# A change to a kernel

A Trainium2 kernel in raw Bass. Each change is traced through the code before it is run; then its result is given, and at the end why.

## The inputs

From the reference program:

~~~python
D_MODEL = 1024
BATCH = 1
SEQ = 512
DEPTH = 2
GRID_W = 64
CTX_LEN = 256
N_MOD = 9
D_FF = 2752
EPS = 1e-6
ATTN_HEADS = 4
Q_LORA = 256
KV_LORA = 128
NOPE_DIM = 128
ROPE_DIM = 64
AXIS_FREQS = ROPE_DIM // 4
V_DIM = 128
ATTN_WIDTH = ATTN_HEADS * V_DIM
ROPE_BASE = 10000.0
SM_SCALE = (NOPE_DIM + ROPE_DIM) ** -0.5
Q_BLOCK = 128
MLSTM_HEADS = 4
MLSTM_DH = 128
MLSTM_WIDTH = MLSTM_HEADS * MLSTM_DH
MLSTM_CHUNK = 64
CONV_K = 3
N_GATES = 4 * MLSTM_HEADS
IN_SIZES = (Q_LORA, KV_LORA, ROPE_DIM, 2 * MLSTM_WIDTH, MLSTM_WIDTH, MLSTM_WIDTH, N_GATES)
D_IN = Q_LORA + KV_LORA + ROPE_DIM + 4 * MLSTM_WIDTH + N_GATES
MIX_WIDTH = ATTN_WIDTH + MLSTM_WIDTH
kernel_name = 'hybrid_mla_mlstm_dit_block'
_drawn_inputs = setup_inputs
def setup_inputs(seed: int = 0) -> dict:
    key = jax.random.key(seed)
    ks = jax.random.split(key, 26)
    f32 = jnp.float32
    L, D = DEPTH, D_MODEL
    def nrm(k, shape, fan):
        return jax.random.normal(k, shape, f32) * (fan ** -0.5)
    def gain(k, shape):
        return 1.0 + 0.05 * jax.random.normal(k, shape, f32)
    i_bias = 0.1 * jax.random.normal(ks[20], (L, 2, MLSTM_HEADS), f32)
    f_bias = jnp.linspace(3.0, 6.0, MLSTM_HEADS, dtype=f32) + 0.1 * jax.random.normal(ks[21], (L, 2, MLSTM_HEADS), f32)
    return {
        'x': jax.random.normal(ks[0], (BATCH, SEQ, D), f32),
        'c': jax.random.normal(ks[1], (BATCH, D), f32),
        'ctx': jax.random.normal(ks[2], (BATCH, CTX_LEN, D), f32),
        'c_ctx': jax.random.normal(ks[3], (D,), f32),
        'w_mod': 0.5 * nrm(ks[4], (L, D, N_MOD * D), D),
        'b_mod': 0.02 * jax.random.normal(ks[5], (L, N_MOD * D), f32),
        'norm_pre': gain(ks[6], (L, 3, D)),
        'norm_post': gain(ks[7], (L, 3, D)),
        'ffn_w_gate': nrm(ks[8], (L, 2, D, D_FF), D),
        'ffn_w_up': nrm(ks[9], (L, 2, D, D_FF), D),
        'ffn_w_down': nrm(ks[10], (L, 2, D_FF, D), D_FF),
        'w_in': nrm(ks[11], (L, D, D_IN), D),
        'q_norm': gain(ks[12], (L, Q_LORA)),
        'w_uq': nrm(ks[13], (L, Q_LORA, ATTN_HEADS * (NOPE_DIM + ROPE_DIM)), Q_LORA),
        'kv_norm': gain(ks[14], (L, KV_LORA)),
        'w_ukv': nrm(ks[15], (L, KV_LORA, ATTN_HEADS * (NOPE_DIM + V_DIM)), KV_LORA),
        'attn_out_norm': gain(ks[16], (L, ATTN_WIDTH)),
        'conv_w': nrm(ks[17], (L, CONV_K, 2 * MLSTM_WIDTH), CONV_K),
        'conv_b': 0.02 * jax.random.normal(ks[18], (L, 2 * MLSTM_WIDTH), f32),
        'gate_b': jnp.stack([i_bias, f_bias], axis=2).reshape(L, 4, MLSTM_HEADS),
        'mlstm_norm': gain(ks[19], (L, MLSTM_WIDTH)),
        'w_out': nrm(ks[22], (L, MIX_WIDTH, D), MIX_WIDTH),
    }
def setup_inputs(seed=0):
    import zlib
    import numpy as np
    out = dict(_drawn_inputs(seed))
    spreads = {}
    factors = {'q_norm': 8.0,
     'kv_norm': 3.548,
     'attn_out_norm': 3.681,
     'conv_b': 8.0,
     'mlstm_norm': 3.385}
    for name, (base, spread) in spreads.items():
        noise = np.random.default_rng([zlib.crc32(name.encode()), seed]).standard_normal(out[name].shape)
        drawn = base * np.exp(spread * noise) if base else spread * noise
        out[name] = __import__('jax').numpy.asarray(drawn.astype(out[name].dtype))
    for name, factor in factors.items():
        out[name] = (out[name] * factor).astype(out[name].dtype)
    return out
~~~

## The kernel

This version passes the check below. Parts that the changes do not touch are left out, as marked.

~~~python
from contextlib import ExitStack
import functools
import numpy as np
import concourse.bass as bass
from concourse import mybir
F32 = mybir.dt.float32
F32R = mybir.dt.float32r
ALU = mybir.AluOpType
ACT = mybir.ActivationFunctionType
AX = mybir.AxisListType
P = 128
D = 1024
KD = D // P
# ... lines 14 to 17 left out
NTC = CTX // P
# ... lines 19 to 25 left out
QL, KVL, NOPE, ROPE, VD = 256, 128, 128, 64, 128
# ... lines 27 to 47 left out
RAW, CONV, MODR, MODR0 = 4, 2, 2, 6
HW = 384
# ... lines 50 to 68 left out
def constants():
# ... lines 70 to 72 left out
    half = ROPE // 4
# ... lines 74 to 106 left out
    return full_halves(l) if (sub, post) in ((0, 0), (0, 1), (1, 0)) else out_halves(l)
# ... lines 108 to 134 left out
def tile_units(t):
    for l in range(L):
        i = t - mix_tile0(l)
        if 0 <= i < MIX_TILES:
# ... lines 139 to 142 left out
            return {UKN_TILE: 2 * HEADS, UVA_TILE: NT, UQN_TILE: 2 * HEADS, UQR_TILE: 4}.get(i, 2)
# ... lines 144 to 168 left out
    before = strassen_tile(t - 2)
# ... lines 170 to 223 left out
        for sub in range(3):
# ... lines 225 to 229 left out
def split_by_pool(t):
    if t < CONV:
        return True
    for l in range(L):
        for sub in range(3):
            i = t - CONV - last_tile0(l, sub) - KD
            if 0 <= i < KD:
                return i in (1, 4, 5, 6, 7)
            i = t - CONV - first_tile0(l, sub)
# ... lines 239 to 244 left out
TAIL = {
    "DVE": [("mean", 1, 0), ("down", 0), ("post", 0, 0), ("down", 1), ("post", 0, 2), ("post", 0, 4), ("down", 2),
            ("post", 0, 6), ("down", 3), ("down", 4), ("mean", 0, 0), ("pre", 0, 0), ("down", 5), ("pre", 0, 2),
            ("down", 6), ("pre", 0, 4), ("down", 7), ("pre", 0, 6)],
    "ACT": [("mean", 1, 0), ("hi", 0), ("ysq", 0), ("hi", 1), ("xsq", 0, 0), ("xsq", 0, 2), ("ysq", 1), ("hi", 2),
            ("xsq", 0, 4), ("hi", 3), ("xsq", 0, 6), ("ysq", 2), ("ysq", 3), ("hi", 4), ("mean", 0, 0), ("ysq", 4),
            ("pre", 0, 0), ("hi", 5), ("ysq", 5), ("pre", 0, 2), ("hi", 6), ("ysq", 6), ("pre", 0, 4), ("ysq", 7),
            ("hi", 7), ("pre", 0, 6)],
    "POOL": [("ysq", 0), ("lo", 1), ("xsq", 0, 0), ("xsq", 0, 2), ("ysq", 1), ("xsq", 0, 4), ("xsq", 0, 6), ("ysq", 2),
             ("ysq", 3), ("lo", 4), ("ysq", 4), ("lo", 5), ("ysq", 5), ("lo", 6), ("ysq", 6), ("ysq", 7), ("lo", 7)],
    "PE": {(0, 6): ("mean", 1, 0), (1, 2): ("spread", 1, 0), (5, 3): ("mean", 0, 0), (5, 6): ("spread", 0, 0)},
}
LEAD = {
    "DVE": [("mean", 1, 1), ("post", 1, 0), ("post", 1, 2), ("post", 1, 4), ("head", 1), ("post", 1, 6), ("pair",),
            ("head", 2), ("mean", 0, 1)] + [("pre", 1, k) for k in PAIRS],
    "ACT": [("mean", 1, 1), ("head", 0), ("xsq", 1, 0), ("xsq", 1, 2), ("head", 1), ("xsq", 1, 4), ("xsq", 1, 6),
            ("head", 2), ("fore", 0), ("mean", 0, 1), ("first",), ("pre", 1, 0), ("head", 3), ("pre", 1, 2),
            ("pre", 1, 4), ("fore", 1), ("pre", 1, 6)],
    "POOL": [("head", 0)] + [("xsq", 1, k) for k in PAIRS[:3]] + [("fore", 0), ("head", 3), ("fore", 1)],
# ... lines 264 to 276 stand in the diff
MOD0_ORDER = [0, 2, 1, 3]
MOD0_BANK = [0, 1, 4, 5]
def turned(u): return (2 + u, 0) if u < 2 else (MOD0_BANK[u], P)
def tail_steps(l, sub, eng):
    if (l, sub) != (L - 1, 2):
# ... lines 282 to 284 left out
    last = [s for s in TAIL[eng] if s[0] not in ("pre", "xsq") and s[:2] != ("mean", 0)] + [("mean", 1, 1)]
# ... lines 286 to 295 left out
def norm_orders():
    sq, mean = {}, {}
    def walk(steps, prev, cur):
        for kind, *at in steps:
            if kind == "mean":
                mean[(prev if at[0] else cur) + tuple(at)] = len(mean)
            if kind == "ysq":
                sq[prev + (1, 1, at[0])] = len(sq)
            if kind == "xsq":
# ... lines 305 to 308 left out
        for sub in range(3):
            walk(lead_steps(l, sub, "ACT"), None if (l, sub) == (0, 0) else (l, sub - 1) if sub else (l - 1, 2),
                 (l, sub))
            for k in range(KD):
                sq[l, sub, 1, 0, k] = len(sq)
            walk(tail_steps(l, sub, "ACT"), (l, sub), after(l, sub))
# ... lines 315 to 328 stand in the diff
MOD_FREE = 8
UP, DOWN = 0, 1
MOD_AT = {
    (0, 0): {(0, UP): [2, 2, 2, 2, 0, 0], (0, DOWN): [0, 2, 2, 2, 2, 2, 2, 2], (1, UP): [2, 4, 2, 2, 2, 4, 2, 4, 2, 2],
             (1, DOWN): [2, 2, 0, 2, 2, 2, 2, 2], (2, UP): [2, 2, 2, 2, 2], (2, DOWN): [2, 2, 2, 2, 2, 2, 2, 0],
# ... lines 334 to 342 left out
def mod_pieces(l, j, g, phase, step):
    at = 0
    for f in range(2 * l + j + 1):
        plan = MOD_AT.get((f // 2, f % 2), {})
        for gg in range(len(GROUPS)):
            for ph in (UP, DOWN):
                for st, n in enumerate(plan.get((gg, ph), [])):
# ... lines 350 to 360 left out
ORDER = [[0, 1, 2, 3, 4, 5], [1, 0, 5, 4, 3, 2]]
# ... lines 362 to 364 left out
def place(d, c): return ORDER[d].index(c)
# ... lines 366 to 389 left out
def hybrid_backbone_kernel(nc, x, c, ctx_in, c_ctx, w_mod, b_mod, norm_pre, norm_post, ffn_w_gate, ffn_w_up,
# ... lines 391 to 393 left out
    with stack:
# ... lines 395 to 407 left out
        raw = sb("raw", [P, RAW, KD * P])
        wsp = sb("wsp", [P, CONV, 2, KD * P], F32R)
# ... lines 410 to 420 left out
        sq2, acc = [scr[:, n] for n in range(NSQ)], [scr[:, 4], scr[:, 5]]
        inv = sb("inv", [P, 2, 3])
        pair2 = [scr[:, 6], scr[:, 5]]
# ... lines 424 to 515 left out
        whi_done, wlo_done, unit_done = sem("whi_done"), sem("wlo_done"), sem("unit_done")
# ... lines 517 to 519 left out
        mod_step, mod_tr, mod_sum = sem("mod_step"), sem("mod_tr"), sem("mod_sum")
        acc_done, pair_done = sem("acc_done"), sem("pair_done")
        sq_done, stat_mm, std_done, inv_done, rstd_done = (
            sem(n) for n in ("sq_done", "stat_mm", "std_done", "inv_done", "rstd_done"))
# ... lines 524 to 576 left out
        def _(sp):
            def load_tile(t, slot, parts):
                sp.wait_ge(wlo_done, splits_before(t - RAW + 1) + RAW)
# ... lines 580 to 594 left out
            def cols_tile(slot, w, at, width=P, k=KD):
                dst = raw[:, slot].rearrange("p (k f) -> p k f", f=P)
# ... lines 597 to 599 left out
            def ffn(l, j):
                t0 = ffn_tile0(l, j)
                wg, wu, wd = ffn_w_gate[l, j], ffn_w_up[l, j], ffn_w_down[l, j]
                for n in range(2):
                    for b in range(2):
                        for wi, w in enumerate((wg, wu)):
                            if t0 >= CONV:
# ... lines 607 to 612 left out
                def half_chunk(t):
                    dst = raw[:, t % RAW].rearrange("p (k f) -> p k f", f=P)
# ... lines 615 to 617 left out
                def down(t, g, s):
# ... lines 619 to 623 left out
                    load_tile(t, at, [(raw[:, at, 0:(G - 1) * P].rearrange("p (k f) -> p k f", f=P),
                                       wd[0:(G - 1) * P].rearrange("(k p) f -> p k f", p=P)[:, :, cols]),
                                      (raw[0:HALF, at, (G - 1) * P:G * P], wd[FF - HALF:FF, cols])])
                    sp.dma_start(raw[HALF:P, at, (G - 1) * P:G * P], wd[FF - HALF:FF, cols]).then_inc(half_in[at], 16)
# ... lines 628 to 640 left out
            def mixer(l):
# ... lines 642 to 648 left out
                for n in range(2):
                    dst = raw[:, t % RAW].rearrange("p (k f) -> p k f", f=P)
# ... lines 651 to 661 left out
                def token_major(a):
                    for q in range(4):
                        dst = raw[:, t % RAW].rearrange("p (k f) -> p k f", f=MW)
# ... lines 665 to 670 left out
                for a in (0, NOPE):
                    dst = raw[:, t % RAW, 0:HEADS * P].rearrange("p (h f) -> p h f", f=P)
                    put([(dst[:, 2 * b:2 * b + 2], kv[:, 2 * b:2 * b + 2, a:a + P]) for b in range(2)])
                uq = w_uq[l].rearrange("(k p) (h c) -> p k h c", p=P, c=NOPE + ROPE)
                dst = raw[:, t % RAW, 0:2 * HEADS * ROPE].rearrange("p (k h f) -> p k h f", k=2, f=ROPE)
                put([(dst[:, k], uq[:, k, :, NOPE:NOPE + ROPE]) for k in range(2)])
                dst = raw[:, t % RAW].rearrange("p (k h f) -> p k h f", k=2, f=NOPE)
# ... lines 678 to 687 left out
                for n in range(2 * KD):
                    if n == RAW + CONV:
# ... lines 690 to 696 left out
                        for half, (a, width) in enumerate(out_halves(l)):
                            sp.dma_start(xT[:, :, a:a + width], spill[:, :, a:a + width]).then_inc(mx_back[half], 16)
# ... lines 699 to 720 left out
                at = slice(i % 2 * 512, (i % 2 + 1) * 512)
                sp.wait_ge(fin_out, i + 1)
                sp.dma_start(out[0, (2 + i // 2) * P:(3 + i // 2) * P, at], xtok[:, i // 2, at]).then_inc(o_out[1], 16)
            sp.wait_ge(o_out[0], 16 * 2)
            sp.wait_ge(o_out[1], 16 * 4)
# ... lines 726 to 732 stand in the diff
                pool.wait_ge(sq_done, SQ_AT[l, sub, post, n, k] + 1)
                if k > 1:
                    pool.wait_ge(acc_done, ADD_AT[l, sub, post, n, k - 1] + 1)
                pool.tensor_tensor(acc[post][:, 0:w], acc[post][:, 0:w], sq2[i % NSQ][:, 0:w], ALU.add
                                   ).then_inc(acc_done, 1)
            def next_lo(t, width=KD * P):
                if t + CONV < ALL_TILES and split_by_pool(t + 2):
                    cs, slot = t % 2, (t + 2) % RAW
                    pool.wait_ge(whi_done, splits_before(t + 2) + 1)
                    pool.wait_ge(wlo_done, splits_before(t + 2) + RAW)
                    at = slice(split_from(t + 2), width)
                    pool.tensor_tensor(wsp[:, cs, 1, at], raw[:, slot, at],
                                       wsp[:, cs, 0, at].bitcast(F32), ALU.subtract).then_inc(wlo_done, 1)
            def first_rows_lo(t):
                pool.wait_ge(fore_hi, fore_no(t) + 1)
                pool.tensor_tensor(wsp[:, t % 2, 1, 0:FORE], raw[:, t % RAW, 0:FORE],
                                   wsp[:, t % 2, 0, 0:FORE].bitcast(F32), ALU.subtract).then_inc(fore_lo, 1)
            def sums_of_inputs(l, j):
# ... lines 751 to 763 left out
                for k in range(h):
                    put(k, f1, late(0, k), low(0, k), ALU.subtract, 0)
                for k in range(h):
                    put(k, tS, late(1, k), low(1, k), ALU.subtract, 0)
                for k in range(h):
                    put(k, f1, f1[:, k, 0:w], tS[:, k, 0:w], ALU.add, 2)
                for k in range(h):
                    put(k, tS, late(0, h + k), late(0, k), ALU.subtract, 3)
                for k in range(h):
                    put(k, f2, late(1, h + k), late(1, k), ALU.subtract, 0)
# ... lines 774 to 779 left out
                for k in range(h):
                    put(k, f4, low(0, h + k), f2[:, k, 0:w], ALU.subtract, 8)
                for k in range(h):
                    put(k, f4, f4[:, k, 0:w], low(1, h + k), ALU.add, 9)
            def sums_of_weights(l, j, g):
# ... lines 785 to 787 left out
                for i in range(G):
                    tg, tu = t0 + 2 * i, t0 + 2 * i + 1
                    gate, up = raw[:, tg % RAW], raw[:, tu % RAW]
                    before = e0 + QUARTERS * (i - 1) + RAW
                    if i == 0:
                        pool.wait_ge(tlo_done, 4 * (2 * l + j + 1))
                        pool.wait_ge(wlo_done, splits_before(t0 - KD) + RAW)
                    pool.wait_ge(raw_in[tg % RAW], 32 * (tg // RAW + 1))
                    pool.wait_ge(raw_in[tu % RAW], 32 * (tu // RAW + 1))
                    if i > 0:
                        pool.wait_ge(wlo_done, before + 4)
                    pool.tensor_tensor(wsum[:, 0], up[:, 0:W], up[:, W:2 * W], ALU.add).then_inc(wsum_done, 1)
                    pool.wait_ge(wsum_done, s0 + 4 * i + 1)
                    if i > 0:
                        pool.wait_ge(wlo_done, before + 6)
                    pool.tensor_tensor(wsum[:, 1], wsum[:, 0], gate[:, 0:W], ALU.subtract).then_inc(wsum_done, 1)
                    if i > 0:
                        pool.wait_ge(wlo_done, before + 7)
                    pool.tensor_tensor(up[:, 0:W], gate[:, 0:W], up[:, 0:W], ALU.subtract).then_inc(wsum_done, 1)
                    pool.wait_ge(wsum_done, s0 + 4 * i + 2)
                    if i > 0:
                        pool.wait_ge(wlo_done, before + 9)
                    pool.tensor_tensor(wsum[:, 2], gate[:, W:2 * W], wsum[:, 1], ALU.subtract).then_inc(wsum_done, 1)
# ... lines 811 to 820 stand in the diff
                    if kind == "head":
                        next_lo(first_tile0(*cur) + at[0])
                    if kind == "fore":
                        first_rows_lo(first_tile0(*cur) + HEAD + 1 + at[0])
                    if kind == "ysq":
                        add(*prev, 1, 1, at[0])
                    if kind == "xsq":
# ... lines 828 to 880 left out
            def fin(l, h):
                pool.wait_ge(frec_done, NORMS * l + h + 1)
                for tt in o_tts(l):
                    k = h * NT + tt
                    v = otok[:, tt, h * MDH:(h + 1) * MDH]
                    pool.tensor_scalar(v, v, mv[:, k, 0:1], stat[:, 2, k:k + 1], ALU.subtract, ALU.mult
# ... lines 887 to 893 left out
            for l in range(L):
                for sub in range(3):
# ... lines 896 to 903 left out
                    steps(lead_steps(l, sub, "POOL"), prev, (l, sub))
# ... lines 905 to 908 left out
                    elif has_sevens(l, sub // 2):
# ... lines 910 to 914 left out
                    steps(tail_steps(l, sub, "POOL"), (l, sub), after(l, sub))
        @block.scalar
        def _(act):
# ... lines 918 to 922 left out
            def w_hi(t, used, width=KD * P):
# ... lines 924 to 929 left out
                act.activation(wsp[:, t % 2, 0, at], raw[:, t % RAW, at], ACT.Copy).then_inc(whi_done, 1)
            def first_rows_hi(t):
                act.wait_ge(raw_in[t % RAW], 32 * (t // RAW + 1))
                act.wait_ge(fore_used, fore_no(t) + 1)
                act.activation(wsp[:, t % 2, 0, 0:FORE], raw[:, t % RAW, 0:FORE], ACT.Copy).then_inc(fore_hi, 1)
            def operand_hi(t0, G, m):
# ... lines 936 to 938 left out
                gate, up = raw[:, tg % RAW], raw[:, tu % RAW]
# ... lines 940 to 945 left out
                act.activation(wsp[:, (t0 + z // 2) % 2, 0, z % 2 * W:(z % 2 + 1) * W], src, ACT.Copy).then_inc(whi_done, 1)
            def square(l, sub, post, n, k):
# ... lines 948 to 950 left out
                elif (l, sub) == (0, 0):
                    act.wait_ge(xev, KD * (n + 1))
                else:
                    act.wait_ge(x_done, KD * (post_event(l, sub, n) - 2) + k + 1)
                if k == 0:
                    last = [MEAN_AT[m] for m in MEANS if m[2] == post and MEAN_AT[m] < MEAN_AT[l, sub, post, n]]
                    if last:
# ... lines 958 to 973 stand in the diff
                        act.wait_ge(acc_done, i - NSQ + 1)
                    dst = sq2[i % NSQ]
                src = y_of(sub) if post else xT
                act.activation(dst[:, 0:w], src[:, k, a:a + w], ACT.Square).then_inc(sq_done, 1)
            def root(l, sub, post, n):
# ... lines 979 to 981 left out
                sums = ps[:, 6 + e % 2, HW:HW + nt]
                act.activation(sums, sums, ACT.Sqrt, bias=epsc).then_inc(std_done, 1)
# ... lines 984 to 990 left out
            def next_hi(t, width=KD * P):
                if t + CONV >= ALL_TILES:
# ... lines 993 to 999 left out
            def steps(which, prev, cur):
                for kind, *at in which:
                    if kind == "hi":
                        k = at[0]
                        next_hi(last_tile0(*prev) + KD + k, last_width(*prev) if k < KD - CONV else KD * P)
                    if kind == "head":
                        next_hi(first_tile0(*cur) + at[0])
                    if kind == "split":
                        for t in range(CONV):
                            w_hi(t, None)
                    if kind == "mean":
# ... lines 1011 to 1013 left out
                    if kind == "place":
# ... lines 1015 to 1021 left out
                    if kind == "gain":
                        a, w = halves_of(*prev, 1)[1]
                        y = yF[:, at[0], a:a + w]
                        act.wait_ge(sq_done, SQ_AT[prev + (1, 1, at[0])] + 1)
# ... lines 1026 to 1031 left out
                    if kind == "xsq":
                        for kk in (at[1], at[1] + 1):
                            square(*cur, 0, at[0], kk)
                    if kind == "pre":
                        for kk in (at[1], at[1] + 1):
                            high(*cur, at[0], kk)
            def first_out(l, sub):
# ... lines 1039 to 1047 left out
                act.wait_ge(acc_done, last_add(l, sub, 0, 1) + 1)
# ... lines 1049 to 1059 left out
            def ffn(l, j):
# ... lines 1061 to 1068 left out
                def gated(n, b):
                    t, q, w = t0 + HEAD * n + 2 * b, q0 + 2 * n + b, hv[n][1]
                    act.wait_ge(unit_done, units_before(t) + 1)
                    act.wait_ge(acc_done, last_add(l, 2 * j, 0, 1) + 1)
# ... lines 1073 to 1090 left out
                def chunk(t, q, k, half=False):
                    lo = OVER if half else 0
# ... lines 1093 to 1100 left out
                    if not half:
# ... lines 1102 to 1110 left out
                def seven(t0, G, i, g):
# ... lines 1112 to 1145 left out
                    if g == len(GROUPS) - 1 and i == OWN_SLOTS:
                        act.wait_ge(mod_sum, mods_after(l, j))
# ... lines 1148 to 1191 left out
            def mixer(l):
# ... lines 1193 to 1217 left out
                for i, (src, halves) in enumerate(((ckv, fh), (cq[:, 0], oh), (cq[:, 1], oh))):
                    for n, (a, w) in enumerate(halves):
# ... lines 1220 to 1224 left out
                        act.activation(sq2[n][:, 0:w], src[:, a:a + w], ACT.Square).then_inc(lsq_done, 1)
# ... lines 1226 to 1369 left out
                half = len(tts) // 2
# ... lines 1371 to 1422 left out
            def mod0_evac(u):
# ... lines 1424 to 1426 left out
                act.activation(macc[:, u % 2, 0:P], ps[:, MOD0_BANK[u], 0:P], ACT.Copy).then_inc(mod0_out, 1)
# ... lines 1428 to 1439 left out
        def _(dve):
# ... lines 1441 to 1445 left out
            def w_lo(t, width=KD * P):
                dve.wait_ge(whi_done, splits_before(t) + 1)
                if fore_no(t) is not None:
                    dve.wait_ge(fore_lo, fore_no(t) + 1)
                at = slice(split_from(t), width)
                dve.tensor_tensor(wsp[:, t % 2, 1, at], raw[:, t % RAW, at],
                                  wsp[:, t % 2, 0, at].bitcast(F32), ALU.subtract).then_inc(wlo_done, 1)
            def operand_lo(t0, G, m):
# ... lines 1454 to 1458 left out
                dve.wait_ge(whi_done, splits_before(t0) + m + 1)
                dve.tensor_tensor(wsp[:, (t0 + z // 2) % 2, 1, at], src, wsp[:, (t0 + z // 2) % 2, 0, at].bitcast(F32),
                                  ALU.subtract).then_inc(wlo_done, 1)
            def next_lo(t, width=KD * P):
# ... lines 1463 to 1469 left out
                if split_by_pool(t + 1):
                    dve.wait_ge(wlo_done, splits_before(t + 2) + RAW)
                w_lo(t + 2, width)
# ... lines 1473 to 1492 left out
            def mod_reduce(u, lm, ul):
# ... lines 1494 to 1497 left out
                ins.then_inc(mod_sum, 1)
            def columns(l, sub, i):
                m, b = modL[l], vecA[:, l]
                part = (1, 0, 2)[i]
                dve.wait_ge(mod_sum, l * MOD_UNITS + 6 * sub + 2 * (part + 1))
# ... lines 1503 to 1508 left out
                sums, bias = m[:, r, 0:nv], b[:, r].unsqueeze(2).broadcast_to([P, KD, nv])
                if part == 0:
                    link(dve.tensor_tensor(gcol[:, 1, :, 0:nv], sums, bias, ALU.add))
                    return
                link(dve.tensor_tensor(colt[:, :, 0:nv], sums, bias, ALU.add))
# ... lines 1514 to 1517 left out
            def first_columns(h):
                b, ks = vecA[:, 0], slice(h * KD // 2, (h + 1) * KD // 2)
                dve.wait_ge(mod_sum, 2 * (h + 1))
# ... lines 1521 to 1526 left out
            def next_columns(l, sub):
                columns(l, sub, 2)
                if has_next(after(l, sub)):
                    columns(*after(l, sub), 0)
                    columns(*after(l, sub), 1)
            def inv_root(l, sub, post, n):
                nt = halves_of(l, sub, post)[n][1] // P
                e = MEAN_AT[l, sub, post, n]
                dve.wait_ge(std_done, e + 1)
                dve.reciprocal(inv[:, e % 2, 0:nt], ps[:, 6 + e % 2, HW:HW + nt]).then_inc(inv_done, 1)
# ... lines 1537 to 1539 left out
            def pre(l, sub, n, k):
# ... lines 1541 to 1558 left out
                for kk in (k, k + 1):
                    dve.wait_ge(hhi_done, KD * p + kk + 1)
                    for s, sw, v in segments(a, w):
                        ins = dve.scalar_tensor_tensor(out=hn[:, 1, kk, s:s + sw], in0=tmp2[kk % 2][:, s - a:s - a + sw],
                                                       scalar=gcol[:, 1, kk, v:v + 1],
                                                       in1=hn[:, 0, kk, s:s + sw].bitcast(F32),
                                                       op0=ALU.add, op1=ALU.subtract)
                    ins.then_inc(hlo_done, 1)
            def post_norm(l, sub, n, k):
# ... lines 1568 to 1571 left out
                if k == 0:
                    if sub == 1:
                        dve.wait_ge(mx_back[n], 16 * (l + 1))
                    elif has_sevens(l, sub // 2):
# ... lines 1576 to 1602 left out
            def steps(which, prev, cur):
                for kind, *at in which:
                    if kind == "down":
                        k = at[0]
                        last_evac(*prev, 1, k, 4 + k % 2)
                        next_lo(last_tile0(*prev) + KD + k, last_width(*prev) if k < KD - CONV else KD * P)
                    if kind == "head":
                        next_lo(first_tile0(*cur) + at[0])
                    if kind == "pair":
                        w = halves_of(*cur, 0)[1][1]
                        dve.wait_ge(sq_done, SQ_AT[cur + (0, 1, KD - 1)] + 1)
                        dve.tensor_tensor(pair2[0][:, 0:w], pair2[0][:, 0:w], pair2[1][:, 0:w], ALU.add
                                          ).then_inc(pair_done, 1)
                    if kind == "mean":
# ... lines 1617 to 1624 stand in the diff
                        first_columns(*at)
                    if kind == "post":
                        post_norm(*prev, *at)
                    if kind == "pre":
                        pre(*cur, *at)
# ... lines 1630 to 1648 left out
            def ffn(l, j):
# ... lines 1650 to 1657 left out
                def active_low(q, b, kc, a, w, lo=0):
                    dve.wait_ge(ahi_done, q + 1)
                    low = aT[0:HALF, kc, 0, a:a + w] if lo else aT[:, kc, 1, a:a + w]
                    dve.tensor_tensor(low, af2[b][lo:P, 0:w], aT[lo:P, kc, 0, a:a + w].bitcast(F32), ALU.subtract
# ... lines 1662 to 1699 left out
                def input_lo(dst, hi, src, w, n):
                    dve.wait_ge(thi_done, 4 * (2 * l + j) + n)
                    dve.tensor_tensor(dst, src[:, :, 0:w], hi.bitcast(F32), ALU.subtract).then_inc(tlo_done, 1)
                def chunk(t, q, k, g, i, half=False):
                    if not half:
# ... lines 1705 to 1707 left out
                    if not half:
                        reduce_last()
                        mods(g, UP, 2 * i + 1)
                    up = units_before(t + 1) if not half else units_before(t)
                    for n, (a, w) in enumerate(hv):
                        activated(q + n, n, k, a, w, n if half else 2 + n, up + n + 1, OVER if half else 0)
                    if half:
# ... lines 1715 to 1717 left out
                def seven(t0, G, i, g):
# ... lines 1719 to 1722 left out
                    def low(m):
                        if m < QUARTERS * G:
                            operand_lo(t0, G, m)
                        elif m % QUARTERS == 1:
                            ahead(t0 + 2 * G - 2)
                        elif m % QUARTERS == 3:
# ... lines 1729 to 1732 left out
                    def active_lo(q, i, n, a):
                        dve.wait_ge(ahi_done, q + n + 1)
                        dve.tensor_tensor(aT[:, i, 1, a:a + w], af2[n][:, 0:w], aT[:, i, 0, a:a + w].bitcast(F32),
                                          ALU.subtract).then_inc(alo_done, 1)
# ... lines 1737 to 1801 left out
            def mixer(l):
# ... lines 1803 to 1857 left out
                def gate_rows():
# ... lines 1859 to 1863 left out
                    def less(dst, x, y):
                        dve.tensor_tensor(dst, x, y, ALU.subtract).then_inc(rsub_done, 1)
# ... lines 1866 to 1990 left out
                def mix_lo(n, k):
# ... lines 1992 to 1994 left out
                    dve.scalar_tensor_tensor(out=mixL[:, k, a:a + w], in0=ps[:, i % 4, 0:w],
                                             scalar=vecB[:, l, VB_AN + k:VB_AN + k + 1],
                                             in1=mixH[:, k, a:a + w].bitcast(F32),
                                             op0=ALU.mult, op1=ALU.subtract).then_inc(mlo_done, 1)
# ... lines 1999 to 2005 left out
                half = len(tts) // 2
                for h in range(MH):
# ... lines 2008 to 2013 left out
                    if h >= 2:
                        moments(h - 2, tts[:half])
# ... lines 2016 to 2020 left out
                    if h >= 2:
                        moments(h - 2, tts[half:])
# ... lines 2023 to 2073 left out
            dve.memset(zeroc, 0.0).then_inc(wlo_done, RAW)
# ... lines 2075 to 2085 left out
            def mod0_place(u):
                dve.wait_ge(mod_tr, u + 1)
                n, bank, at = 4 * MOD0_ORDER[u], *turned(u)
                dve.tensor_copy(modT[:, n:n + 4],
                                ps[:, bank, at:at + P].rearrange("p (a b) -> p a b", b=32)[:, :, 0:2]
                                ).then_inc(mod_sum, 1)
            rows_evac(0)
            for i in range(2 * KD):
# ... lines 2094 to 2105 stand in the diff
                    late = mixer(l) if sub == 1 else ffn(l, sub // 2)
                    if late is not None:
                        next_columns(l, sub)
                    last_pass(l, sub, late)
                    steps(tail_steps(l, sub, "DVE"), (l, sub), after(l, sub))
# ... lines 2111 to 2119 left out
        def _(pe):
# ... lines 2121 to 2124 left out
            def weight(cs, at, width=P):
                return lambda p: wsp[:, cs, p, at:at + width]
            def mean(l, sub, post, n):
                nt = halves_of(l, sub, post)[n][1] // P
                e = MEAN_AT[l, sub, post, n]
                if e >= 2:
                    rstd_used(*MEANS[e - 2])
                pe.wait_ge(acc_done, last_add(l, sub, post, n) + 1)
                sums = [acc[post]]
                if paired(l, sub, post, n, KD - 1):
                    pe.wait_ge(pair_done, pairs_at(l, sub))
                    sums.append(pair2[0])
# ... lines 2137 to 2146 stand in the diff
                                        start=m == 0, stop=m == len(sums) - 1)
                ins.then_inc(stat_mm, 1)
            def rstd_used(l, sub, post, n):
                if post:
                    pe.wait_ge(yr_done, KD * (post_event(l, sub, n) + 1))
# ... lines 2152 to 2161 left out
            def mod_first(u, quarters=range(4)):
                if u >= 2:
                    pe.wait_ge(vev, 2 * L)
                for j in quarters:
                    m = 4 * u + j
                    pe.wait_ge(mod0_in[m % MODR0], 16 * (m // MODR0 + 1))
                    for kk in range(2):
                        for b in range(4):
                            ins = pe.matmul(ps[32 * b:32 * b + 32, MOD0_BANK[u], 0:P], silz[:, 2 * j + kk],
                                            modw0[:, m % MODR0, kk, b * P:(b + 1) * P],
                                            start=j == 0 and kk == 0, stop=j == 3 and kk == 1)
                    ins.then_inc(mod0_used, 1)
            def mod0_turn(u):
                pe.wait_ge(mod0_out, u + 1)
                bank, at = turned(u)
                pe.transpose(ps[:, bank, at:at + P], macc[:, u % 2, 0:P], ident).then_inc(mod_tr, 1)
            def mod_turn(u):
                pe.wait_ge(mod_step, mod_steps(4 * (u - MOD0) + 4))
                pe.wait_ge(mod_sum, u)
# ... lines 2181 to 2190 left out
            def output(bank, cs, G, a, w, x, ready=None, half=False, halfway=None):
                for k in range(G):
                    if ready is not None:
                        ready(k)
                    if half and k == G - 1:
# ... lines 2196 to 2204 left out
                if ready is not None:
                    ready(G)
            def last_output(l, sub, n, dt, s, ready=None):
                a, w = halves_of(l, sub, 1)[n]
                pe.wait_ge(wlo_done, splits_before(last_tile0(l, sub) + KD * n + dt) + 1 + RAW)
                pe.wait_ge(yadd_done, last_down0(l, sub) + KD * n + dt + 1)
                output(4 + s % 2, (last_tile0(l, sub) + s) % 2, last_width(l, sub) // P, a, w, mix_input if sub == 1 else active_input,
                       ready)
# ... lines 2213 to 2230 left out
            def active(q, G, n):
                def ready(k):
# ... lines 2233 to 2235 left out
                return ready
            def mixed_part(l, dt, first):
                a, w = halves_of(l, 1, 1)[0]
                t = last_tile0(l, 1) + dt
                if first:
                    pe.wait_ge(wlo_done, splits_before(t) + 1 + RAW)
# ... lines 2242 to 2248 left out
            def head(l, sub, n, k, ready):
                t = first_tile0(l, sub) + HEAD * n + k
                a, w = halves_of(l, sub, 0)[n]
                if fore_no(t) is None:
                    pe.wait_ge(wlo_done, splits_before(t) + 1 + RAW)
                else:
                    assert ready is None
                    ready = lambda k: rows_split(t, k)
                output(HEAD_BANKS[n][k], t % 2, KD, a, w, normal, ready,
                       halfway=fore_used if fore_no(t + 2) is not None else None)
            def rows_split(t, k):
                if k == 0 and fore_no(t) is not None:
                    pe.wait_ge(fore_lo, fore_no(t) + 1)
                if k == (0 if fore_no(t) is None else KD // 2):
                    pe.wait_ge(wlo_done, splits_before(t) + 1 + RAW)
            def warm(bank, count):
                for _ in range(count):
                    pe.matmul(ps[:, bank, 0:P], ident, ident, start=True, stop=True)
            def head_pair(l, sub, n, ready, free):
                t = first_tile0(l, sub) + HEAD * n
                a, w = halves_of(l, sub, 0)[n]
                for k in range(0, KD, 2):
                    for i in range(2):
                        if (k, i) == (0, 1) and free is not None:
                            pe.wait_ge(*free)
                        for kk in (k, k + 1):
                            rows_split(t + i, kk)
                            if i == 0:
                                ready(kk)
# ... lines 2278 to 2283 left out
            def first_tile(i, ks, ready):
                a, w = halves_of(0, 0, 0)[0]
                pe.wait_ge(wlo_done, splits_before(i) + 1 + RAW)
                for k in ks:
                    ready(k)
                    ins = three(ps[:, HEAD_BANKS[0][i], 0:w], weight(i, k * P), lambda p: normal(p, k, a, w),
                                k == 0, k == KD - 1)
                if ks[-1] == KD - 1:
                    ins.then_inc(unit_done, 1)
# ... lines 2293 to 2320 left out
            def rows_out(i):
                tt, half = NTC + i // 2, i % 2
# ... lines 2323 to 2346 left out
            def ffn(l, j):
# ... lines 2348 to 2362 left out
                def chunk(t, q, first, half, g, i):
                    for wi, freed in ((0, silu_done), (1, amul_done))[:1 if half else 2]:
                        pe.wait_ge(wlo_done, splits_before(t + wi) + 1 + RAW)
# ... lines 2366 to 2375 left out
                def product(t0, G, m, bank, x):
                    z = operand_slot(G, m)
                    pe.wait_ge(wlo_done, splits_before(t0) + m + 1 + RAW)
# ... lines 2379 to 2408 left out
                for g, (c0, G) in enumerate(GROUPS):
# ... lines 2410 to 2421 left out
                    for s in range(KD):
                        pe.wait_ge(wlo_done, splits_before(t0 + s) + 1 + RAW)
# ... lines 2424 to 2433 left out
            def mixer(l):
# ... lines 2435 to 2437 left out
                def split(i):
                    pe.wait_ge(wlo_done, splits_before(t0 + i) + 1 + RAW)
# ... lines 2440 to 2638 left out
                def head_out(h, z, d):
# ... lines 2640 to 2644 left out
                    pe.wait_ge(c_done, state_no(l, h, d, max(place(d, tt) for tt in tts) - 1) + 1)
                    for m, tt in enumerate(tts):
                        dst = ps[:, 4 + 2 * z + d, m * WORD:(m + 1) * WORD]
                        at, k = slice(tt * P, (tt + 1) * P), place(d, tt)
# ... lines 2649 to 2652 left out
                def mix_turns(n, ks, idle=0):
                    a, w = oh[n]
                    for k in ks:
# ... lines 2656 to 2658 left out
                        elif k < HEADS + 2:
# ... lines 2660 to 2730 left out
            mod_first(0)
            x_turns(1)
            mod_first(1)
            pe.wait_ge(xev, 2 * KD)
            mod0_turn(0)
# ... lines 2736 to 2743 stand in the diff
            mod_first(2, (0, 1))
# ... lines 2745 to 2759 stand in the diff
                    late = mixer(l) if sub == 1 else ffn(l, sub // 2)
                    last_pass(l, sub, late)
                    tail(tail_steps(l, sub, "PE"), (l, sub), after(l, sub))
_INS = ["x", "c", "ctx", "c_ctx", "w_mod", "b_mod", "norm_pre", "norm_post", "ffn_w_gate", "ffn_w_up", "ffn_w_down",
        "w_in", "q_norm", "w_uq", "kv_norm", "w_ukv", "attn_out_norm", "conv_w", "conv_b", "gate_b", "mlstm_norm",
# ... lines 2765 to 2780 left out
~~~

## The check

Each version is built for the chip and then run in the instruction-level simulator with its race detector on. The run must end, and the outputs must be finite and agree with the reference within bounds. A version can fail by a data race, a semaphore race, a deadlock, NaN or inf, wrong values, a read of memory that it has not written, or a refusal by the build. The simulator fills memory that was never written with NaN and refuses most reads of bytes that still belong to an earlier tile.

## Change 1, to the kernel above

~~~diff
--- before.py
+++ after.py
@@ -264,13 +264,13 @@
     "PE": {(0, 5): ("mean", 1, 1), (0, 6): ("spread", 1, 1), (3, 4): ("mean", 0, 1), (3, 6): ("spread", 0, 1)},
 }
 FIRST = {
-    "DVE": [("split",), ("pre", 0, 0), ("pre", 0, 2), ("place", 2), ("place", 3), ("columns", 1), ("pre", 0, 4),
+    "DVE": [("pre", 0, 0), ("pre", 0, 2), ("place", 2), ("place", 3), ("columns", 1), ("pre", 0, 4),
             ("root", 1), ("pre", 0, 6), ("head", 0), ("pre", 1, 0), ("head", 1), ("pre", 1, 2), ("head", 2),
             ("pre", 1, 4), ("head", 3), ("pre", 1, 6)],
     "ACT": [("split",), ("pre", 0, 0), ("xsq", 1, 0), ("xsq", 1, 2), ("pre", 0, 2), ("place", 2), ("xsq", 1, 4),
             ("xsq", 1, 6), ("place", 3), ("pre", 0, 4), ("root", 1), ("pre", 0, 6), ("head", 0), ("pre", 1, 0),
             ("head", 1), ("first",), ("pre", 1, 2), ("head", 2), ("pre", 1, 4), ("head", 3), ("pre", 1, 6)],
-    "POOL": [("split",), ("xsq", 1, 0), ("xsq", 1, 2)],
+    "POOL": [("split",), ("xsq", 1, 0), ("xsq", 1, 2), ("xsq", 1, 4), ("xsq", 1, 6)],
     "PE": {(0, KD // 2 + 2): ("spread", 0, 1)},
 }
 FIRST_STATS = [("xsq", 0, k) for k in PAIRS] + [("mean", 0, 0), ("mean", 0, 1)]
@@ -315,14 +315,13 @@
     return sq, mean
 SQ_AT, MEAN_AT = norm_orders()
 MEANS = sorted(MEAN_AT, key=MEAN_AT.get)
-def paired(l, sub, post, n, k): return (l, sub) != (0, 0) and not post and n == 1 and k >= KD - 2
+def paired(l, sub, post, n, k): return not post and n == ((l, sub) != (0, 0)) and k >= KD - 2
 def single(l, sub, post, n, k): return (l, sub) != (0, 0) and not post and n == 0 and k == KD - 1
-def loose(l, sub, post, n, k): return (l, sub, post) == (0, 0, 0) and k >= KD // 2
-ADD_AT = {at: i for i, at in enumerate(at for at in sorted(SQ_AT, key=SQ_AT.get) if at[-1] > 0 and not paired(*at) and not single(*at) and not loose(*at))}
+ADD_AT = {at: i for i, at in enumerate(at for at in sorted(SQ_AT, key=SQ_AT.get) if at[-1] > 0 and not paired(*at) and not single(*at))}
 def last_add(l, sub, post, n):
     at = (l, sub, post, n)
-    return ADD_AT[at + (KD - 1 - 2 * paired(*at, KD - 1) - single(*at, KD - 1) - KD // 2 * loose(*at, KD - 1),)]
-def pairs_at(l, sub): return 3 * l + sub
+    return ADD_AT[at + (KD - 1 - 2 * paired(*at, KD - 1) - single(*at, KD - 1),)]
+def pairs_at(l, sub): return 3 * l + sub + 1
 NSQ = 4
 MOD_UNITS = 2 * NMOD
 MOD0 = 4
@@ -726,7 +725,7 @@
         @block.gpsimd
         def _(pool):
             def add(l, sub, post, n, k):
-                if k == 0 or single(l, sub, post, n, k) or loose(l, sub, post, n, k):
+                if k == 0 or single(l, sub, post, n, k) or (n == 0 and paired(l, sub, post, n, k)):
                     return
                 i = ADD_AT[l, sub, post, n, k]
                 w = halves_of(l, sub, post)[n][1]
@@ -811,10 +810,10 @@
             def steps(which, prev, cur):
                 for kind, *at in which:
                     if kind == "split":
-                        pool.wait_ge(whi_done, 2)
-                        pool.wait_ge(wlo_done, RAW + 1)
-                        pool.tensor_tensor(wsp[:, 1, 1], raw[:, 1], wsp[:, 1, 0].bitcast(F32), ALU.subtract
-                                           ).then_inc(wlo_done, 1)
+                        for t in range(CONV):
+                            pool.wait_ge(whi_done, t + 1)
+                            pool.tensor_tensor(wsp[:, t, 1], raw[:, t], wsp[:, t, 0].bitcast(F32), ALU.subtract
+                                               ).then_inc(wlo_done, 1)
                     if kind == "lo":
                         k = at[0]
                         next_lo(last_tile0(*prev) + KD + k, last_width(*prev) if k < KD - CONV else KD * P)
@@ -958,16 +957,11 @@
                         act.wait_ge(stat_mm, last[-1] + 1)
                     dst = acc[post]
                 elif paired(l, sub, post, n, k):
-                    if k == KD - 1:
+                    if k == KD - 1 and (l, sub) != (0, 0):
                         act.wait_ge(stat_mm, MEAN_AT[(l, sub - 1, 1, 1) if sub else (l - 1, 2, 1, 1)] + 1)
                     dst = pair2[k - KD + 2]
                 elif single(l, sub, post, n, k):
                     dst = pair2[0]
-                elif loose(l, sub, post, n, k):
-                    i = ADD_AT[l, sub, post, n, 1]
-                    if k == KD - 1:
-                        act.wait_ge(acc_done, i + 1)
-                    dst = (sq2[(i + 3) % NSQ], pair2[1], pair2[0], sq2[i % NSQ])[k - KD // 2]
                 else:
                     i = ADD_AT[l, sub, post, n, k]
                     if i >= NSQ:
@@ -1617,8 +1611,6 @@
                         inv_root(*(prev if at[0] else cur), *at)
                     if kind == "root":
                         inv_root(*cur, 0, *at)
-                    if kind == "split":
-                        w_lo(0)
                     if kind == "place":
                         mod0_place(*at)
                     if kind == "columns":
@@ -2094,12 +2086,14 @@
                 dve.wait_ge(xtr, i + 1)
                 n, k = i // KD, i % KD
                 dve.tensor_copy(xT[:, k, n * HW:(n + 1) * HW], ps[:, 2 + i % 4, 0:HW]).then_inc(xev, 1)
+            dve.wait_ge(sq_done, SQ_AT[0, 0, 0, 0, KD - 1] + 1)
+            dve.tensor_tensor(pair2[0], pair2[0], pair2[1], ALU.add).then_inc(pair_done, 1)
             mod0_place(0)
             for i in range(1, 2 * L):
                 rows_evac(i)
+            inv_root(0, 0, 0, 0)
             mod0_place(1)
             first_columns(0)
-            inv_root(0, 0, 0, 0)
             for l in range(L):
                 for sub in range(3):
                     steps(lead_steps(l, sub, "DVE"), (l, sub - 1) if sub else (l - 1, 2), (l, sub))
@@ -2137,10 +2131,6 @@
                 if single(l, sub, post, n, KD - 1):
                     pe.wait_ge(sq_done, SQ_AT[l, sub, post, n, KD - 1] + 1)
                     sums.append(pair2[0])
-                if loose(l, sub, post, n, KD - 1):
-                    pe.wait_ge(sq_done, SQ_AT[l, sub, post, n, KD - 1] + 1)
-                    i = ADD_AT[l, sub, post, n, 1]
-                    sums += [sq2[(i + 3) % NSQ], pair2[1], pair2[0], sq2[i % NSQ]]
                 for t in range(nt):
                     for m, s in enumerate(sums):
                         ins = pe.matmul(ps[:, 6 + e % 2, HW + t:HW + t + 1], s[:, t * P:(t + 1) * P], ones[:, 0:1],
@@ -2736,8 +2726,9 @@
             pe.wait_ge(vec_in, 16 * (11 * L - 8))
             for i in range(1, 2 * L):
                 turn_rows(i)
+            mean(0, 0, 0, 0)
             mod0_turn(1)
-            mean(0, 0, 0, 0)
+            warm(7, 3)
             spread(0, 0, 0, 0)
             half = KD // 2
             ready = input_ready(0, 0, 0)
@@ -2745,15 +2736,15 @@
             first_tile(0, range(2), ready)
             mod_first(2, (2, 3))
             first_tile(1, range(2), ready)
+            mod_first(3, (0,))
             first_tile(0, range(2, half), ready)
-            mod_first(3, (0, 1))
+            mod_first(3, (1,))
+            first_tile(1, range(2, half), ready)
+            mod_first(3, (2,))
             mod0_turn(2)
-            first_tile(1, range(2, half), ready)
+            mod_first(3, (3,))
+            mod0_turn(3)
             mean(0, 0, 0, 1)
-            mod_first(3, (2, 3))
-            mod0_turn(3)
-            pe.wait_ge(mod_sum, 3)
-            warm(MOD0_BANK[2], 6)
             for l in range(L):
                 for sub in range(3):
                     lead(lead_steps(l, sub, "PE"), (l, sub - 1) if sub else (l - 1, 2), (l, sub))
~~~

### Trace

1. Diff in order:
 - `FIRST`: DVE loses `("split",)`; POOL gains `("xsq",1,4)` and `("xsq",1,6)`.
 - `paired`, `ADD_AT`, `last_add`, `pairs_at`: `loose` goes, (0,0) n=0 becomes paired, pair numbers rise by 1. Touches `acc_done`, `pair_done`, scr slots.
 - Pool `add`: returns early for n==0 paired.
 - Pool `split`: both tiles, waits on `whi_done` only.
 - ACT `square`: no `stat_mm` wait for (0,0) k=7; `loose` branch removed.
 - DVE steps: `w_lo(0)` removed.
 - DVE prologue: pair add inserted, `inv_root(0,0,0,0)` moved ahead of `mod0_place(1)`.
 - PE `mean`: loose sums removed.
 - PE prologue: `mean` moved before `mod0_turn(1)`, `warm(7, 3)` added, unit 3 quarters spread out, `mod_sum` wait and bank 4 warm removed.

2. Numbering. For (0,0), n=0: `n == False`, so k=6,7 are paired and adds are k=1..5, indices 0..4. For n=1: `1 == False` is false, adds are k=1..7, indices 5..11. For other (l,sub) the comparison is with True, as before. `last_add(0,0,0,0)` takes k=5, index 4; `last_add(0,0,0,1)` takes k=7, index 11. Pool now lists `xsq` 1 up to k=7, so `acc_done` can reach 12. `add` would meet a missing key only for n==1 paired elsewhere, but LEAD's POOL stops at `PAIRS[:3]`, k=5.

3. Squares on ACT, n=0: k=0 to `acc[0]` (scr 4), k=1..5 to sq2 0,1,2,3,0. k=5 has i=4 and waits `acc_done` 1, met by the add of k=1. k=6 goes to scr 6, k=7 to scr 5. scr 5 is also `acc[1]`; does skipping the `stat_mm` wait expose it? There is no earlier post mean; `acc[1]` is first used by (0,0,1,...), whose input follows PE output, which follows the first norm. Nothing to protect.
 n=1: k=0 waits `stat_mm` 1 before overwriting `acc[0]`; k=1 is i=5, slot 1, waits `acc_done` 2; k=7 is i=11, slot 3, waits 8. Every reuse waits for the add four back.

4. DVE pair add. It waits `sq_done` for k=7, so scr 5 and 6 are both written. It is an SBUF fp32 `tensor_tensor`, legal. It uses the full `pair2` width where the step version uses `0:w`. Does it read unwritten columns? The allocation of `scr` is left out. `HW = 384`, two halves of 768 tokens, and sums placed at column `HW` fit a scr row of exactly 384, but the line is unseen. PE waits `pair_done` `pairs_at(0,0)` = 1; (0,1) now waits 2. The counts agree.

5. Could the pair add deadlock? DVE has finished all 16 `xev` copies. ACT's squares need `xev` 8 and pool adds; pool adds need squares. PE is at `mod0_turn(0)` or `turn_rows`, which no square waits on. DVE then continues to `rows_evac`. No cycle in the printed lines.

6. Pool split and `wlo_done`. The removed wait was RAW+1 = 5, covering the memset's 4 and DVE's tile 0. Can pool's increments now meet a wait meant for the memset? PE waits 5 for tile 0 and 6 for tile 1; pool alone gives 2, so 5 needs the memset plus tile 0, and 6 needs both tiles. Is the memset ordered before pool's increments? It precedes DVE's `xev` copies; ACT squares wait `xev`, and pool's adds wait `sq_done` before `split`. `load_tile`'s own `wlo_done` wait gives a second path where tiles 0 and 1 use it. The two pool increments come from one engine: each Q7 core takes its share in order, and completion requires all eight cores, so tile 0 cannot complete after tile 1.

7. Bytes of the split. Pool reads `raw[:, t]` and `wsp[:, t, 0]` after `whi_done` t+1; ACT wrote the hi after the load. SP refills slot 0 for tile 4 at `splits_before(1)+RAW` = 5, after pool's tile 0. DVE's first `w_lo(2)` in `head 0` takes the `split_by_pool(1)` branch and waits 6. The removed `w_lo(0)` carried only a `whi_done` wait, which the later `w_lo` repeats.

8. PE prologue. `mean(0,0,0,0)` writes bank 6 columns from 384. It formerly followed `mod0_turn(1)`, whose wait is `mod0_out`, an ACT order. Mean now waits `acc_done` 5 and `pair_done` 1. Does it clash with DVE `rows_evac(1..3)`? The row banks are left out; `mod_first` waits `vev` 2L only for banks 4 and 5, pointing there. DVE then runs `inv_root`, needing `std_done`, after ACT's root, after mean: PE needs nothing from DVE past `rows_evac`. Acyclic.

9. `inv_root` before `mod0_place(1)`: `inv_done` no longer implies that bank 3 has been read. Who uses it? `spread(0,0,0,0)`, whose target is unseen; sums parked at column 384 of banks 6/7 suggest columns 0:384 of the same bank. `first_tile` waits for `pre`, which stays after `mod0_place(1)` on DVE.

10. `warm(7, 3)` writes bank 7 columns 0:128. Mean e=0 and its sqrt and reciprocal are in bank 6; bank 7 is first used by mean e=1, later on PE. mod0 banks are 0,1,4,5, turns 2,3,4,5. No printed reader of bank 7 is pending.

11. Quarters of unit 3: j=0 first with `start`, j=3 last, and 0,1,2,3 in order, so `mod0_used` counts stay. `mod0_turn(2)` lands in bank 4 columns 128..255 while bank 5's group is open; a different bank, so no bits are cleared. It waits `mod0_out` 3: ACT's place 2 comes after `pre 0 2`, whose inputs do not need unit 3. ACT's place 3 comes after `xsq` 1 6, which needs pool's adds. `mod0_turn(3)` then frees DVE's `place` 3. `mean(0,0,0,1)` waits 12 adds, all reachable without PE.

12. Removed `mod_sum` 3 wait guarded DVE's read of bank 4 before the warm matmuls in it. What still orders later writes to bank 4 or 5? PE's remaining rows k≥4 need `pre 0 4`, which DVE issues after `place` 2 and 3. That also covers bank 5, which the old wait of 3 never did. Old warm matmuls are gone with it.

13. Weighing: no printed line shows a fault. The riskiest access is the earlier `spread` after the moved `inv_root`, with the full-width pair add next; both rest on unseen lines. The riskiest printed change, pool's split without the `wlo_done` wait, is closed by PE's waits of 5 and 6 and the `xev` to `sq_done` chain. The forecast is a pass.

Verdict before the run: it passes the check (chance of passing: 81 in 100).

### Result

The version passed the check. It also gave the right result on a Trainium2 chip.

## Why change 1 passed

A near version deadlocked:

~~~text
DeadlockException: Deadlock detected!
simulate(): machine quiescent with 43 timeline(s) still parked — deadlock:
  core 0 I-100: parked on SemWait { wait: SyncWait { sync_type: semaphore, id: 136, ant_name: Some("wlo_done"), wait_mode: sem_ge_imm, wait_value: Some(7), wait_reg: None }, receive_overhead_ns: 0 }
  core 0 I-16410: parked on SemWait { wait: SyncWait { sync_type: semaphore, id: 149, ant_name: Some("acc_done"), wait_mode: sem_ge_imm, wait_value: Some(12), wait_reg: None }, receive_overhead_ns: 29 }
[cut]
~~~

From that version to this one:

~~~diff
--- before.py
+++ after.py
@@ -271,5 +271,5 @@
             ("xsq", 1, 6), ("place", 3), ("pre", 0, 4), ("root", 1), ("pre", 0, 6), ("head", 0), ("pre", 1, 0),
             ("head", 1), ("first",), ("pre", 1, 2), ("head", 2), ("pre", 1, 4), ("head", 3), ("pre", 1, 6)],
-    "POOL": [("split",), ("xsq", 1, 0), ("xsq", 1, 2)],
+    "POOL": [("split",), ("xsq", 1, 0), ("xsq", 1, 2), ("xsq", 1, 4), ("xsq", 1, 6)],
     "PE": {(0, KD // 2 + 2): ("spread", 0, 1)},
 }
~~~

The rule is counting from the code: `acc_done` must reach the value that `mean` waits for. For block (0,0) the change removes `loose`, so the second half, n=1, now adds k=1..7 on Pool. The first half has adds k=1..5, indices 0..4, so n=1 takes indices 5..11. `pe.wait_ge(acc_done, last_add(l, sub, post, n) + 1)` therefore asks for 12.

Pool issues those adds only for the steps in its own list. `("xsq", 1, 4), ("xsq", 1, 6)` in `"POOL"` supply k=4..7 and bring 5 + 7 = 12.

The near version lacks them. Pool stops at k=3, with `acc_done` at 5 + 3 = 8. ACT can still finish its squares, since k=7 waits for 8, but the mean never starts. The message shows the parked wait for `acc_done` 12. DVE then likely stops at `("root", 1)`, because `std_done` depends on that mean, and never reaches `("head", 0)`, which splits tile 2. That fits the other parked wait, `wlo_done` 7, likely the load of tile 6.

In the kernel before the change, `loose` kept k=4..7 out of `ADD_AT` and `mean` summed those squares directly, so the short Pool list sufficed.

The trace in hindsight. The forecast was right. Step 2 decided it: it numbered the n=1 adds 5..11 and matched them with Pool's list, so "`acc_done` can reach 12"; step 11 compared that with the mean's wait.

Step 11 is false in "waits 12 adds, all reachable without PE". The n=1 adds follow the k=0 square, which waits for `stat_mm` 1, and that comes from PE's `mean(0, 0, 0, 0)`. That mean is earlier on PE, so no cycle forms; step 3 had the wait right.

The width of `scr` in step 4, and the row banks and spread target in steps 8 and 9, rested on left-out lines. The run without a race report and the correct chip result show no fault there.

To carry over. When a change makes more elements pass through a counted accumulation, check that the engine's own step list issues every newly numbered add, by comparing the last increment it can reach with the consumer's wait.
